# A change to a kernel

A Trainium2 kernel in raw Bass. Each change is traced through the code before it is run; then its result is given, and at the end why.

## The inputs

From the reference program:

~~~python
D_MODEL = 1024
BATCH = 1
SEQ = 1024
DEPTH = 1
DEC_BATCH = 8
DEC_SEQ = 4
PAST_LEN = 1024
PAGE_SIZE = 128
D_MIX = D_MODEL
D_A = D_MIX // 2
A_GROUPS = 8
A_GDIM = D_A // A_GROUPS
CHUNK = 128
D_B = D_MIX - D_A
NSA_HEADS = 8
HEAD_DIM = D_B // NSA_HEADS
NSA_KV_HEADS = 2
HPG = NSA_HEADS // NSA_KV_HEADS
KV_DIM = NSA_KV_HEADS * HEAD_DIM
CMP_LEN = 32
CMP_STRIDE = 16
CMP_HID = 2 * HEAD_DIM
SEL_BLOCK = 64
SEL_TOP = 16
WINDOW = 512
QBLOCK = 128
REL_BUCKETS = 32
REL_MAX_DIST = 128
MEM_LEN = 256
XA_HEADS = 4
XA_HEAD_DIM = D_MODEL // XA_HEADS
D_FF = 2816
CONV_W = 3
D_IN = 2 * D_A + D_B + 6 * KV_DIM + 3 * NSA_HEADS
NORM_EPS = 1e-6
NEG_INF = -1e30
FORCE_BONUS = 1e4
kernel_name = 'nsa_gmlp_hybrid_step'
~~~

The reference program's inputs, by name, type and shape:

~~~text
x_prompt: float32 [1, 1024, 1024]
x_sample: float32 [8, 4, 1024]
mem_prompt: float32 [1, 256, 1024]
cache_cmp_k: float32 [1, 80, 128, 2, 64]
cache_cmp_v: float32 [1, 80, 128, 2, 64]
cache_sel_k: float32 [1, 80, 128, 2, 64]
cache_sel_v: float32 [1, 80, 128, 2, 64]
cache_win_k: float32 [1, 8, 512, 2, 64]
cache_win_v: float32 [1, 8, 512, 2, 64]
cache_mem_k: float32 [1, 8, 256, 4, 256]
cache_mem_v: float32 [1, 8, 256, 4, 256]
state_conv: float32 [1, 8, 2, 2816]
page_table: int32 [8, 8]
g_mix: float32 [1, 1024]
w_in: float32 [1, 1024, 2328]
w_s: float32 [1, 8, 128, 128]
b_s: float32 [1, 8, 128]
ln_v_g: float32 [1, 512]
ln_v_b: float32 [1, 512]
w_cmp1_k: float32 [1, 32, 64, 128]
b_cmp1_k: float32 [1, 128]
w_cmp2_k: float32 [1, 128, 64]
b_cmp2_k: float32 [1, 64]
pe_cmp_k: float32 [1, 32, 64]
w_cmp1_v: float32 [1, 32, 64, 128]
b_cmp1_v: float32 [1, 128]
w_cmp2_v: float32 [1, 128, 64]
b_cmp2_v: float32 [1, 64]
pe_cmp_v: float32 [1, 32, 64]
rel_bias: float32 [32, 8]
g_a: float32 [1, 512]
g_b: float32 [1, 512]
w_o: float32 [1, 1024, 1024]
g_xa: float32 [1, 1024]
g_mem: float32 [1, 1024]
w_xq: float32 [1, 1024, 1024]
w_mk: float32 [1, 1024, 1024]
w_mv: float32 [1, 1024, 1024]
w_xo: float32 [1, 1024, 1024]
g_ffn: float32 [1, 1024]
w_up: float32 [1, 1024, 2816]
w_gate: float32 [1, 1024, 2816]
conv_w: float32 [1, 3, 2816]
conv_b: float32 [1, 2816]
w_down: float32 [1, 2816, 1024]
g_final: float32 [1024]
~~~

## The kernel

This version passes the check below. Parts that the changes do not touch are left out, as marked.

~~~python
import math
from contextlib import ExitStack
import numpy as np
import concourse.bass as bass
from concourse import mybir
F32 = mybir.dt.float32
F32R = mybir.dt.float32r
I32 = mybir.dt.int32
ALU = mybir.AluOpType
ACT = mybir.ActivationFunctionType
AX = mybir.AxisListType
P = 128
D = 1024
# ... lines 14 to 16 left out
T = SEQ + NS * TS
# ... lines 18 to 33 left out
FF = 2816
FC = FF // P
# ... lines 36 to 60 left out
    def __init__(self, nc, K, tag, x, gain, pieces, sq, root, bank, adds=3, chunks=KD):
        S = K.sem
        self.chunks, self.halves = chunks, chunks // 4
        self.nc, self.K, self.x, self.gain, self.pieces, self.sq, self.r, self.bank, self.adds = \
            nc, K, x, gain, pieces, sq, root, bank, adds
        self.squared, self.summed, self.total, self.std = (S(f"{tag}_{n}") for n in ("squares", "sums", "total", "std"))
# ... lines 67 to 93 left out
    def root(self, act, p, free=None):
# ... lines 95 to 113 left out
def gather(sp, K, half, name, first=0, count=NS // 2):
# ... lines 115 to 133 left out
def mixer_parts(nc):
    WR = TMW - 2 * DA
    with ExitStack() as mem:
        sb = lambda name, shape, side="left": mem.enter_context(nc.sbuf_tensor(name, shape, F32R, side=side))
# ... lines 138 to 148 left out
def output_parts(nc):
    with ExitStack() as mem:
        sb = lambda name, shape: mem.enter_context(nc.sbuf_tensor(name, shape, F32R))
        x3_high, x3_low = sb("out_x_high", [P, 4, T]), sb("out_x_low", [P, 4, T])
        sb("out_pad", [P, O_VT - 8 * T])
        w_high, w_low = sb("out_w_high", [P, 2, D]), sb("out_w_low", [P, 2, D])
    with ExitStack() as mem:
        mem.enter_context(nc.sbuf_tensor("first_pad", [P, 2 * KD * T], F32))
        first = mem.enter_context(nc.sbuf_tensor("first_xo", [P, 2, D], F32))
    return x3_high, x3_low, w_high, w_low, first
def mixer_inputs(nc, K, I, O):
# ... lines 160 to 191 left out
    f_high, f_low, done, taken, u_made = S("fm_w_high"), S("fm_w_low"), S("fm_product"), S("fm_taken"), S("u_made")
    oh_came, product, rows, stored = S("bias_came"), S("bias_product"), S("bias_rows"), S("bias_dram")
    cuts = [(a, min(a + 512, L)) for a in range(0, L, 512)]
    def landing(i):
# ... lines 196 to 563 left out
def compress_phase(nc, K, I, O):
# ... lines 565 to 573 left out
    first, hidden, second, out, biased = S("cmp_first"), S("cmp_hidden"), S("cmp_second"), S("cmp_out"), S("cmp_bias")
# ... lines 575 to 577 left out
    ones, sums = c[:, 168:169], [c[:, 320 + P * v:320 + P * (v + 1)] for v in range(2)]
# ... lines 579 to 717 left out
def sample_attention(nc, K, I):
# ... lines 719 to 733 left out
    came_c, zeroed, prep = K.sample_came, S("sa_zeroed"), S("sa_prep")
    pb, bias_done, scores, taken = S("sa_bias_product"), S("sa_bias"), S("sa_scores"), S("sa_scores_taken")
# ... lines 736 to 926 left out
def prompt_attention(nc, K, I):
    S = K.sem
    ar = K.big[:, O_HT:BIG]
    first = K.first_strips
# ... lines 931 to 940 left out
    turned, copied, pv, o_taken = S("pa_turned"), S("pa_turned_taken"), S("pa_pv"), S("pa_o_taken")
# ... lines 942 to 1113 left out
def mix_output(nc, K, I, O, mkt, mv, qx):
    S = K.sem
    M, FM = K.top[:, O_M:O_FM], K.top[:, O_FM:O_VT]
    in_high, in_low = K.mix_parts[0], K.mix_parts[1]
    x3_high, x3_low, w_high, w_low = K.out_parts[:4]
    xg = K.memory
    landing = [FM[:, 6336 + D * u:6336 + D * (u + 1)] for u in range(2)]
# ... lines 1121 to 1140 left out
    squared, summed, total, std, inverted = S("xa_squares"), S("xa_sums"), S("xa_total"), S("xa_std"), S("xa_inverted")
# ... lines 1142 to 1154 left out
    with nc.Block() as block:
# ... lines 1156 to 1175 left out
        def _(act):
# ... lines 1177 to 1188 left out
            def x_square(c):
# ... lines 1190 to 1192 left out
                nc.scalar.activation(x_sq[c % 2] if c else acc, K.XT[:, c, :], ACT.Square).then_inc(squared, 1)
            for s in range(STEPS + 2):
# ... lines 1195 to 1198 left out
                if s >= 2:
# ... lines 1200 to 1202 left out
                    nc.scalar.activation(in_high[:, k:k + 4, a:b], x[:, :, a:b], ACT.Copy).then_inc(ht_high, 1)
# ... lines 1204 to 1222 left out
            for p, (a, b) in enumerate(PIECES):
                act.wait_ge(total, p + 1)
# ... lines 1225 to 1228 left out
        def _(dve):
            def low_weights(n):
# ... lines 1231 to 1233 left out
                nc.vector.tensor_tensor(w_low[:, n % 2], landing[n % 2], w_high[:, n % 2], ALU.subtract).then_inc(w_made, 1)
            def x_lows(c):
                h, l = x_part(c)
                dve.wait_ge(x_high, c + 1)
                nc.vector.scalar_tensor_tensor(l, K.XT[:, c, :], K.gains[:, 2, c:c + 1], h, ALU.mult, ALU.subtract).then_inc(x_low, 1)
# ... lines 1239 to 1244 left out
            for s in range(STEPS + 2):
# ... lines 1246 to 1250 left out
                if s >= 2:
# ... lines 1252 to 1254 left out
                    nc.vector.tensor_tensor(in_low[:, k:k + 4, a:b], x[:, :, a:b], in_high[:, k:k + 4, a:b], ALU.subtract).then_inc(ht_low, 1)
# ... lines 1256 to 1264 left out
            for c in range(KD):
                for x, (a, b) in enumerate(PIECES):
                    dve.wait_ge(wo_done, 3 * c + x + 1)
                    nc.vector.tensor_tensor(K.XT[:, c, a:b], K.bank[BANKS[c % 2][x]][:, 0:b - a], K.XT[:, c, a:b], ALU.add).then_inc(added, 1)
# ... lines 1269 to 1290 left out
        def _(pe):
# ... lines 1292 to 1345 left out
            def spread(p):
# ... lines 1347 to 1350 left out
                nc.tensor.matmul(K.bank[4 + p % 2][:, 0:b - a], K.ones[:, :], acc[:, a:b], start=True, stop=True).then_inc(total, 1)
# ... lines 1352 to 1372 left out
class CrossSample:
    def __init__(self, K):
# ... lines 1375 to 1378 left out
        after = [slot(top, o) for o in (0, 2048, O_FM, O_FM + 2048)]
# ... lines 1380 to 1387 left out
        self.zeroed, self.q_ready = S("xs_zeroed"), S("xs_q")
# ... lines 1389 to 1392 left out
def cross_prompt(nc, K, I, qx, mkt, mv, sample):
# ... lines 1394 to 1400 left out
    turned, taken, pv, o_taken, vch = S("xp_turned"), S("xp_turned_taken"), S("xp_pv"), S("xp_o_taken"), S("xp_dve")
    with nc.Block() as block:
# ... lines 1403 to 1409 left out
        def _(pool):
            nc.gpsimd.memset(sample.qbd, 0.0).then_inc(sample.zeroed, 1)
        @block.tensor
        def _(pe):
# ... lines 1414 to 1422 left out
            def turn(t):
                pe.wait_ge(probs, t + 1)
                for b in range(2):
                    if t:
                        pe.wait_ge(taken, 2 * (t - 1) + b + 1)
# ... lines 1428 to 1431 left out
            def out(t):
                for b in range(2):
                    pe.wait_ge(taken, 2 * t + b + 1)
# ... lines 1435 to 1453 left out
        def _(dve):
# ... lines 1455 to 1471 left out
            dve.wait_ge(sample.zeroed, 1)
# ... lines 1473 to 1475 left out
            for t in range(n):
                for b in range(2):
# ... lines 1478 to 1480 left out
                    nc.vector.tensor_copy(pt[t % 2][:, 4 * b:4 * b + 4, :],
                                          K.bank[4 + b][:, :].rearrange("p (b n) -> p b n", b=4)).then_inc(taken, 1)
# ... lines 1483 to 1487 left out
        def _(act):
# ... lines 1489 to 1497 left out
            def out(t):
                for b in range(2):
                    act.wait_ge(pv, 2 * t + b + 1)
                    nc.scalar.activation(K.HT[:, 4 * b:4 * b + 4, t * P:(t + 1) * P],
                                         K.bank[6 + b][:, :].rearrange("p (c n) -> p c n", c=4), ACT.Copy).then_inc(o_taken, 1)
# ... lines 1503 to 1510 left out
def cross_sample(nc, K, I, sample, landing, w_came):
# ... lines 1512 to 1515 left out
    neg, exps, probs, turned, taken = S("xs_negmax"), S("xs_exp"), S("xs_probs"), S("xs_turned"), S("xs_turned_taken")
# ... lines 1517 to 1519 left out
    with nc.Block() as block:
        @block.sync
        def _(sp):
# ... lines 1523 to 1535 left out
            for c in range(2):
                sp.dma_start(landing[c], I["w_xo"][c]).then_inc(w_came[c], 16)
        @block.tensor
        def _(pe):
            pe.wait_ge(sample.q_ready, KD)
            for half in range(2):
# ... lines 1542 to 1556 left out
                pe.wait_ge(taken, half + 1)
# ... lines 1558 to 1572 left out
        def _(dve):
            link = Chain(dve, vch)
            def lows(first, last):
                for c in range(first, last):
                    dve.wait_ge(parted, c + 1)
                    nc.vector.tensor_tensor(low[:, c, 0:SEQ], K.HT[:, c, 0:SEQ], high[:, c, 0:SEQ], ALU.subtract)
            for half in range(2):
# ... lines 1580 to 1586 left out
                nc.vector.tensor_copy(pt, K.bank[1][:, 0:2 * P].rearrange("p (m r) -> p m r", m=2)).then_inc(taken, 1)
# ... lines 1588 to 1597 left out
        def _(act):
            for half in range(2):
# ... lines 1600 to 1604 left out
                for c in range(4 * half, 4 * half + 4):
                    nc.scalar.activation(high[:, c, 0:SEQ], K.HT[:, c, 0:SEQ], ACT.Copy).then_inc(parted, 1)
HALF, QUART = T // 2, T // 4
BLK = 4 * P
# ... lines 1609 to 1616 stand in the diff
    with ExitStack() as shown:
        b_plain = shown.enter_context(nc.sbuf_tensor("ff_in_plain", [P, KD * T], F32))
    high, low = sb("ff_in_high", [P, KD, T], F32R), sb("ff_in_low", [P, KD, T], F32R)
    landing = sb("ff_weights", [P, 2, D])
    mid = sb("ff_row", [P, 2704])
    w_high = sb("ff_weights_high", [P, 2, D], F32R)
    w_low = sb("ff_weights_low", [P, 2, D], F32R, side="right")
    state = sb("ff_state", [P, FC * 16], side="right")
    with ExitStack() as shown:
        t_plain = shown.enter_context(nc.sbuf_tensor("ff_sums_plain", [P, 4, 4, HALF], F32, side="right"))
        acts_plain = shown.enter_context(nc.sbuf_tensor("ff_acts_plain", [P, KD * T], F32, side="right"))
    t_low = sb("ff_sums_low", [P, 4, 4, HALF], F32R, side="right")
    t_high = sb("ff_sums_high", [P, 4, 4, HALF], F32R, side="right")
# ... lines 1630 to 1634 left out
    ext = mid[:, 0:1074]
    rows = [mid[:, 1074:1074 + T], x[:, 5120 + 2 * T:5120 + 3 * T]]
    root = [K.x_tail[:, 256:256 + HALF], mid[:, 2130:2130 + HALF]]
    co = mid[:, 2660:2704].rearrange("p (c n) -> p c n", c=FC)
    prev = state[:, 0:FC * 16].rearrange("p (c n) -> p c n", c=FC)
    cwb = K.x_tail[:, 800:800 + FC * 4].rearrange("p (c n) -> p c n", c=FC)
    es = ext[:, 1026:1074].rearrange("p (n q) -> p n q", n=NS)
    XR = t_plain[:, :, :, :].rearrange("p i k n -> p (i k n)").rearrange("p (c n) -> p c n", c=KD)
    flat = lambda a: a.rearrange("p k n -> p (k n)")
    th_flat = t_high[:, :, :, :].rearrange("p i k n -> p (i k n)")
# ... lines 1645 to 1648 left out
    for of, plain in ((th_flat, acts_plain), (high_flat, b_plain)):
        by = lambda a, o: a[:, o:o + 4 * T].rearrange("p (c n) -> p c n", c=4)
        acts.append((by(of, 0), by(of, 4 * T), by(plain, 4 * T)))
# ... lines 1652 to 1655 left out
    squared, summed, total, std, inverted = S("ffn_squares"), S("ffn_sums"), S("ffn_total"), S("ffn_std"), S("ffn_inverted")
    spilled, x_scaled = [S(f"ff_x_spilled{i}") for i in range(2)], S("ff_x_scaled")
    XB = KD // 2
    BANKS = [(0, 1, 2), (5, 6, 7)]
    w_split, low_done = ([S(f"ff_{s}_{y}") for s in ("up", "gate")] for y in ("high", "low"))
    t_sum, t_split, t_made, t_made_pool = S("ff_t_sum"), S("ff_t_high"), S("ff_t_low"), S("ff_t_low_pool")
    block_sum, block_high, block_low = S("ff_block_sum"), S("ff_block_high"), S("ff_block_low")
    small, zeroed = S("ff_small_came"), S("ff_zeroed")
    ended, copied, taken = S("ff_products"), S("ff_partial_copied"), S("ff_products_taken")
    scaled_up, conv_done, gelu_done, vch = S("ff_up_scaled"), S("ff_conv_done"), S("ff_gelu"), S("ff_dve")
    act_made, act_kept = S("ff_act"), [S(f"ff_act_kept{i}") for i in range(2)]
# ... lines 1667 to 1678 left out
    CL_ = FC - 1
    def slot_of(j):
        if j < 4:
            at = slice(BLK * (j % 2), BLK * (j % 2) + BLK)
            return w_high[:, j // 2, at], w_low[:, j // 2, at]
        o = 2 * BLK * (j - 4)
        return early[:, o:o + BLK], early[:, o + BLK:o + 2 * BLK]
    def moving(j):
        if j in (3, 2, 4, 5):
            i = {4: 0, 2: 1, 3: 2, 5: 3}[j]
            return t_high[:, i], t_low[:, i]
# ... lines 1690 to 1703 stand in the diff
        if b >= 40:
            o = 2 * BLK * (b - 40)
            return low_flat[:, o:o + BLK], low_flat[:, o + BLK:o + 2 * BLK]
        return slot_of(RING[b % 7])
    parts = [(p, c, c + (4 if p < E else 2)) for p in range(E + 1) for c in range(0, KD, 4 if p < E else 2)]
    LOADS = [(0, 0, 8)] + [(g, h, 4) for g in range(1, 6) for h in range(2)]
    with nc.Block() as block:
        @block.sync
        def _(sp):
            def spill(c):
                if c >= 2:
                    sp.wait_ge(x_scaled, c - 1)
                sp.wait_ge(added, 3 * (c + 1))
                sp.dma_start(K.x_dram[:, c, :], K.XT[:, c, :]).then_inc(spilled[c % 2], 16)
            def up_gate(c):
# ... lines 1719 to 1726 stand in the diff
                    sp.dma_start(landing[:, s], I[name][c]).then_inc(came[s], 16)
            def keep(c):
                sp.wait_ge(act_made, c + 1)
                sp.dma_start(K.acts_dram[c], rows[c % 2]).then_inc(act_kept[c % 2], 16)
            def load_acts(g):
# ... lines 1732 to 1734 left out
                if g == 1:
                    sp.wait_ge(ended, END1)
                elif g > 1:
                    sp.wait_ge(down_done, TILE * (g - 1))
                for c in range(a, b):
                    sp.wait_ge(act_kept[c % 2], 16 * (c // 2 + 1))
                    sp.dma_start(acts[g % 2][2][:, c - a, :], K.acts_dram[c]).then_inc(a_came[c - a], 16)
            def load_down(n):
                g, h, blocks = LOADS[n]
                if n:
                    sp.wait_ge(d_low, 8 + 4 * (n - 1))
                else:
                    sp.wait_ge(block_low, 7 * (FC - 2) + 2)
                src = I["w_down0"] if g == 0 else I["w_down"][g - 1][:, 2048 * h:2048 * h + 2048]
                sp.dma_start(flat(landing[:, :, :]), src).then_inc(d_came, 16)
            for n in range(2, 4):
                sp.wait_ge(low_done[n % 2], n // 2)
                sp.dma_start(landing[:, n % 2], I["w_xo"][n]).then_inc(came[n % 2], 16)
            for c in range(KD):
                n = c + 4
                if n < KD + 2:
                    sp.wait_ge(low_done[n % 2], n // 2)
                    of = I["w_xo"][n] if n < KD else I[("w_up", "w_gate")[n - KD]][0]
                    sp.dma_start(landing[:, n % 2], of).then_inc(came[n % 2], 16)
# ... lines 1759 to 1762 left out
            for c in range(1, CL_):
                up_gate(c + 1)
                keep(c - 1)
            for i in range(2):
                sp.wait_ge(spilled[i], 16 * XB)
            sp.wait_ge(ended, 2 + block_at(CL_ - 1, 6))
# ... lines 1769 to 1772 left out
            keep(CL_ - 1)
            load_acts(1)
            load_down(1)
            sp.wait_ge(conv_done, FC)
            sp.dma_start(O["conv_p"], co).then_inc(K.out_sem, 16)
            sp.dma_start(O["conv_s"], prev).then_inc(K.out_sem, 16)
            keep(CL_)
# ... lines 1780 to 1784 left out
            for n, (p, c, e) in enumerate(parts):
# ... lines 1786 to 1790 left out
        def _(pool):
            def first(s):
                pool.wait_ge(w_split[s], XB + 1)
                nc.gpsimd.tensor_tensor(w_low[:, s], landing[:, s], w_high[:, s], ALU.subtract).then_inc(low_done[s], 1)
            def t_part(n, i):
                pool.wait_ge(t_split, n)
                nc.gpsimd.tensor_tensor(t_low[:, i], t_plain[:, i], t_high[:, i], ALU.subtract).then_inc(t_made_pool, 1)
            def blocks(c):
                for j in range(7):
                    h, l = slot_of(j)
                    of = {0: landing[:, 0, 0:BLK], 1: landing[:, 0, BLK:D], 2: temp[1], 3: temp[2], 4: temp[0],
# ... lines 1802 to 1819 stand in the diff
                h, l = down_block(b)
                o = w * (b if g == 0 else b % 4)
                pool.wait_ge(d_split, b + 1)
                nc.gpsimd.tensor_tensor(l[:, 0:w], flat(landing[:, :, :])[:, o:o + w], h[:, 0:w], ALU.subtract).then_inc(d_low, 1)
        @block.tensor
        def _(pe):
            def plain(s, q, of, ks=range(KD)):
                a, b = ENDS[q]
                for k in ks:
                    ws = slice(k * P, (k + 1) * P)
                    for n, (wt, h) in enumerate(((w_high, high), (w_high, low), (w_low, high))):
                        last = nc.tensor.matmul(K.bank[of][:, 0:QUART], wt[:, s, ws], h[:, k, a:b],
                                                start=k + n == 0, stop=k == KD - 1 and n == 2)
                return last
            def product(c, j):
# ... lines 1835 to 1837 left out
                pe.wait_ge(block_low, block_at(c, j))
                for q in range(2):
                    for k in range(4):
                        ws = slice(k * P, (k + 1) * P)
                        for m, (wt, xs) in enumerate(((wh, xh), (wh, xl), (wl, xh))):
                            last = nc.tensor.matmul(K.bank[2 * slot + q][:, 0:QUART], wt[:, ws], xs[:, k, q * QUART:(q + 1) * QUART],
                                                    start=opens and k + m == 0, stop=k == 3 and m == 2,
# ... lines 1845 to 1873 stand in the diff
                product(c, 6)
            def down_tile(bank, piece, o, g, b):
                lo, hi = piece
# ... lines 1877 to 1879 left out
                for c in range(n):
                    ws = slice(c * P, (c + 1) * P)
                    for m, (wt, xs) in enumerate(((wh, ah), (wl, ah), (wh, al))):
# ... lines 1883 to 1885 left out
            def terms(bank, slot, p, k, xh, xl):
                a, b = PIECES[p]
                ws = slice(k * P, (k + 1) * P)
                for m, (wt, h) in enumerate(((w_high, xh), (w_high, xl), (w_low, xh))):
# ... lines 1890 to 1902 left out
            pe.wait_ge(low_done[0], XB + 1)
            pe.wait_ge(added, 3 * (KD - 1))
            for k in range(KD):
                pe.wait_ge(low_made, k + 1)
                for q in range(4):
                    last = plain(0, q, q, (k,))
            last.then_inc(ended, 1)
            pe.wait_ge(added, PRODUCTS)
            pe.wait_ge(summed, KD - 1)
            for q, (a, b) in enumerate(ENDS):
                nc.tensor.matmul(K.bank[4 + q][:, 0:QUART], K.ones[:, :], acc[:, a:b], start=True, stop=True).then_inc(total, 1)
            pe.wait_ge(low_done[1], XB + 1)
            for q in range(4):
# ... lines 1916 to 1925 stand in the diff
            last.then_inc(ended, 1)
            pe.wait_ge(block_low, block_at(CL_, 1))
            pe.wait_ge(taken, takes(CL_ - 1, 4))
# ... lines 1929 to 1935 stand in the diff
                    pe.wait_ge(d_low, 8 * g + o + 1)
                    for p in range(3):
                        n = g * TILE + o * 3 + p
                        if n == 4:
                            pe.wait_ge(act_made, FC)
# ... lines 1941 to 1943 left out
            pe.wait_ge(a_low, FC)
# ... lines 1945 to 1955 left out
            for n, c in enumerate((0, 4, 5, 6, 7)):
# ... lines 1957 to 1959 left out
            last.then_inc(norm.total, 1)
        @block.scalar
        def _(act):
            def weights(s):
                act.wait_ge(came[s], 16 * XB + 16)
                nc.scalar.activation(w_high[:, s], landing[:, s], ACT.Copy).then_inc(w_split[s], 1)
            def xo_weights(n):
                act.wait_ge(came[n % 2], 16 * (n // 2 + 1))
                nc.scalar.activation(w_high[:, n % 2], (first_xo if n < 2 else landing)[:, n % 2], ACT.Copy).then_inc(w_split[n % 2], 1)
            def scale(c):
                act.wait_ge(low_made, c + 1)
                act.wait_ge(spilled[c % 2], 16 * (c // 2 + 1))
                nc.scalar.activation(K.XT[:, c, :], K.XT[:, c, :], ACT.Copy, scale=K.gains[:, 4, c:c + 1]).then_inc(x_scaled, 1)
            def block_part(c, j):
                h, _ = slot_of(j)
                of = {0: landing[:, 0, 0:BLK], 1: landing[:, 0, BLK:D], 2: temp[1], 3: temp[2], 4: temp[0],
                      5: landing[:, 1, BLK:D], 6: temp[1]}[j]
# ... lines 1977 to 1992 stand in the diff
                nc.scalar.activation(rows[c % 2], rows[c % 2], ACT.Gelu_apprx_tanh).then_inc(gelu_done, 1)
            def down_weights(b):
                g = b // 8
# ... lines 1996 to 1998 left out
                if b < 3:
                    act.wait_ge(ended, 2 + block_at(CL_ - 1, 6))
                elif b < 7 or b == 40:
                    act.wait_ge(ended, END1)
                elif b < 40:
                    act.wait_ge(down_done, 3 * (b - 6))
                o = w * (b if g == 0 else b % 4)
                nc.scalar.activation(down_block(b)[0][:, 0:w], flat(landing[:, :, :])[:, o:o + w], ACT.Copy).then_inc(d_split, 1)
            def act_part(g):
                a, b = GROUPS_DOWN[g]
                for c in range(a, b):
                    act.wait_ge(a_came[c - a], 16 * (g + 1 if c - a < 2 else g))
                    nc.scalar.activation(acts[g % 2][0][:, c - a, :], acts[g % 2][2][:, c - a, :], ACT.Copy).then_inc(a_split, 1)
            xo_weights(0)
            nc.scalar.activation(xo_high[:, :, SEQ:T], K.HT[:, :, SEQ:T], ACT.Copy).then_inc(sample_high, 1)
            xo_weights(1)
            for c in range(KD):
# ... lines 2016 to 2021 left out
                if c > 1:
                    act.wait_ge(summed, c - 1)
                nc.scalar.activation(x_sq if c else acc, K.XT[:, c, :], ACT.Square).then_inc(squared, 1)
# ... lines 2025 to 2059 stand in the diff
                down_weights(b)
            gelu(CL_)
            for b in range(3, 8):
                down_weights(b)
# ... lines 2064 to 2067 left out
            for p, (a, b) in enumerate(ENDS[:E]):
# ... lines 2069 to 2073 left out
            act.wait_ge(norm.total, E)
# ... lines 2075 to 2079 left out
        def _(dve):
# ... lines 2081 to 2085 left out
            def xo_weights(n):
                dve.wait_ge(w_split[n % 2], n // 2 + 1)
                nc.vector.tensor_tensor(w_low[:, n % 2], (first_xo if n < 2 else landing)[:, n % 2], w_high[:, n % 2], ALU.subtract).then_inc(low_done[n % 2], 1)
            def low_part(c):
                dve.wait_ge(high_made, c + 1)
                nc.vector.scalar_tensor_tensor(low[:, c, :], K.XT[:, c, :], K.gains[:, 4, c:c + 1], high[:, c, :],
                                               ALU.mult, ALU.subtract).then_inc(low_made, 1)
            def t_part(n, i):
                dve.wait_ge(t_split, n)
                nc.vector.tensor_tensor(t_low[:, i], t_plain[:, i], t_high[:, i], ALU.subtract).then_inc(t_made, 1)
            def scale_up(c, second, of):
                if second:
                    nc.vector.tensor_tensor(ext[:, 2 + HALF:2 + SEQ], of[:, 0:SEQ - HALF], root[1][:, 0:SEQ - HALF], ALU.mult)
                    nc.vector.tensor_tensor(es[:, :, 2:6], of[:, SEQ - HALF:HALF].rearrange("p (n q) -> p n q", n=NS),
                                            root[1][:, SEQ - HALF:HALF].rearrange("p (n q) -> p n q", n=NS), ALU.mult).then_inc(scaled_up, 1)
                else:
                    nc.vector.tensor_tensor(ext[:, 2:2 + HALF], of, root[0], ALU.mult).then_inc(scaled_up, 1)
            def conv(c):
# ... lines 2104 to 2109 left out
                nc.vector.tensor_scalar(ct[:, 0:SEQ], ext[:, 0:SEQ], wt[0], wt[3], ALU.mult, ALU.add)
                link(nc.vector.tensor_scalar(cs, es[:, :, 0:4], wt[0], wt[3], ALU.mult, ALU.add))
                nc.vector.scalar_tensor_tensor(ct[:, 0:SEQ], ext[:, 1:SEQ + 1], wt[1], ct[:, 0:SEQ], ALU.mult, ALU.add)
                link(nc.vector.scalar_tensor_tensor(cs, es[:, :, 1:5], wt[1], cs, ALU.mult, ALU.add))
                nc.vector.tensor_copy(co[:, c, 0:2], ext[:, SEQ:SEQ + 2])
                nc.vector.tensor_copy(old, es[:, :, 4:6])
                nc.vector.scalar_tensor_tensor(ct[:, 0:SEQ], ext[:, 2:SEQ + 2], wt[2], ct[:, 0:SEQ], ALU.mult, ALU.add)
# ... lines 2117 to 2119 left out
            def gate(c, of=None):
                ct = rows[c % 2]
                dve.wait_ge(gelu_done, c + 1)
                for h in range(2):
                    last = nc.vector.tensor_tensor(ct[:, HALF * h:HALF * (h + 1)], ct[:, HALF * h:HALF * (h + 1)], root[h], ALU.mult)
# ... lines 2125 to 2134 stand in the diff
                    if h == 0:
                        nc.vector.tensor_tensor(two(ext[:, 2:2 + HALF]), slots[0], two(root[0]), ALU.mult).then_inc(taken, 1)
                    else:
                        nc.vector.tensor_tensor(ext[:, 2 + HALF:2 + HALF + QUART], K.bank[2][:, 0:QUART], root[1][:, 0:QUART], ALU.mult)
                        m = SEQ - HALF - QUART
# ... lines 2140 to 2149 stand in the diff
                dve.wait_ge(gelu_done, c + 1)
# ... lines 2151 to 2161 stand in the diff
                up1, up2, g1, g2 = landing[:, 0, 0:BLK], landing[:, 0, BLK:D], landing[:, 1, 0:BLK], landing[:, 1, BLK:D]
# ... lines 2163 to 2186 stand in the diff
                dve.wait_ge(ended, 2 + block_at(c, 4))
                dve.wait_ge(taken, takes(c, 1))
                nc.vector.tensor_tensor(two(gates[:, HALF:T]), slots[3], two(gates[:, HALF:T]), ALU.add).then_inc(taken, 1)
            def gate_first(c):
                dve.wait_ge(ended, 2 + block_at(c, 5))
                nc.vector.tensor_tensor(two(gates[:, 0:HALF]), slots[2], two(x2), ALU.add).then_inc(taken, 1)
            def second_up(c):
                dve.wait_ge(ended, 2 + block_at(c, 6))
# ... lines 2195 to 2201 stand in the diff
            nc.vector.tensor_tensor(xo_low[:, :, SEQ:T], K.HT[:, :, SEQ:T], xo_high[:, :, SEQ:T], ALU.subtract).then_inc(sample_low, 1)
            xo_weights(1)
            for c in range(KD):
                for p, (a, b) in enumerate(PIECES):
                    dve.wait_ge(xo_done, 3 * c + p + 1)
                    nc.vector.tensor_tensor(K.XT[:, c, a:b], K.bank[BANKS[c % 2][p]][:, 0:b - a], K.XT[:, c, a:b], ALU.add).then_inc(added, 1)
# ... lines 2208 to 2215 left out
            A, B = slice(0, HALF), slice(HALF, T)
            dve.wait_ge(x_scaled, 4)
            nc.vector.tensor_tensor(t_plain[:, 0], K.XT[:, 0:4, B], K.XT[:, 0:4, A], ALU.subtract).then_inc(t_sum, 1)
            dve.wait_ge(x_scaled, KD)
# ... lines 2220 to 2227 stand in the diff
            dve.wait_ge(inverted, 2)
# ... lines 2229 to 2254 stand in the diff
                a, b = GROUPS_DOWN[g]
                for c in range(a, b):
                    dve.wait_ge(a_split, c + 1)
                    nc.vector.tensor_tensor(acts[g % 2][1][:, c - a, :], acts[g % 2][2][:, c - a, :], acts[g % 2][0][:, c - a, :],
                                            ALU.subtract).then_inc(a_low, 1)
            act_part(0)
            plain_chunk(CL_)
            plain_gate(CL_)
# ... lines 2263 to 2283 left out
            for p, (a, b) in enumerate(ENDS):
# ... lines 2285 to 2305 left out
def program(nc, I, O):
    ctx = ExitStack()
    with ctx:
        K = Places()
        K.n_out, K.page_regs = 0, None
        first_part, K.sems = ExitStack(), []
# ... lines 2312 to 2314 left out
        K.sem = phase_sem
        sb = lambda name, shape, dt=F32: ctx.enter_context(nc.sbuf_tensor(name, shape, dt))
        K.ident = sb("ident", [P, P])
        K.ones = sb("ones", [P, P])
        K.gains = sb("gains", [P, 6, KD])
        K.GT = sb("gates_by_token", [P, TILES, 3 * H])
        K.GS = sb("gates_by_head", [P, H, TILES - 1, 3])
        K.stat = sb("stat", [P, 3, 3 * TILES])
        K.eps = sb("eps", [P, 1])
        K.rtok = K.stat[:, 0, 2 * TILES:3 * TILES]
        K.table = sb("table", [BUCKETS + 1, H])
        K.page_table = sb("pages", [1, NS * NPAGE], I32)
        K.n_pool = I["pool_sel"].shape[0]
        x_place, big_place, top_place = ExitStack(), ExitStack(), ExitStack()
        K.mix_parts = mixer_parts(nc)
        K.out_parts = output_parts(nc)
        x = x_place.enter_context(nc.sbuf_tensor("x", [P, TILES * D], F32, side="right"))
        K.big = big_place.enter_context(nc.sbuf_tensor("big", [P, BIG], F32, side="right"))
        K.top = top_place.enter_context(nc.sbuf_tensor("top", [P, TOP], F32))
        K.ps = ctx.enter_context(nc.psum_tensor("ps", [P, 8 * 512], F32))
        K.bank = [K.ps[:, 512 * b:512 * (b + 1)] for b in range(8)]
        K.XT = x[:, 0:KD * T].rearrange("p (c n) -> p c n", c=KD)
        K.HT = K.big[:, O_HT:O_W].rearrange("p (k n) -> p k n", k=KD)
        K.x_all = x
        K.U = K.top[:, O_M:O_M + 4 * T].rearrange("p (c n) -> p c n", c=4)
        K.V = K.top[:, O_M + TILES * DA:O_FM].rearrange("p (t n) -> p t n", t=TILES)
        K.BT = K.top[:, O_M + TILES * DA:O_M + TILES * DA + 4 * T].rearrange("p (c n) -> p c n", c=4)
        K.FM = K.top[:, O_FM:O_VT].rearrange("p (c n) -> p c n", c=8)
        K.VT = K.top[:, O_VT:O_TMP].rearrange("p (t n) -> p t n", t=TILES)
        cp = K.top[:, O_CP:TOP]
        K.KCP, K.VCP = cp[:, 0:63], cp[:, 64:192]
        K.KCS = cp[:, 192:696].rearrange("p (n c) -> p n c", n=NS)
        K.VCS = cp[:, 696:1720].rearrange("p (n c) -> p n c", n=NS)
        K.vec_dram = nc.dram_tensor("bias_rows", [H, VECS + VECW], F32).ap()
        K.x_dram = nc.dram_tensor("residual_kept", [P, KD, T], F32).ap()
        K.acts_dram = nc.dram_tensor("activations_kept", [FC, P, T], F32).ap()
        K.gates_dram = nc.dram_tensor("sample_gates", [SROWS, 3 * H], F32).ap()
        K.out_sem, K.gates_sem, K.wtm_sem, K.gating_sem, K.x_came = (
            ctx.enter_context(nc.semaphore(name)) for name in
            ("outputs_written", "gates_in_dram", "token_major_weights", "gating_operands", "x_came_again"))
        K.slots = [x[:, 0:8192], K.big[:, O_HT:O_HT + 8192]]
        K.slots_came = [K.sem(f"pages_half{i}") for i in range(2)]
# ... lines 2357 to 2359 left out
        K.sample_small = (e[:, 0:128], e[:, 128:256], e[:, 256:384].rearrange("p (h n) -> p h n", h=2), e[:, 384:401],
                          e[:, 402:406], e[:, 408:416], e[:, 416:422].rearrange("p (h b) -> p h b", h=2), e[:, 424:438])
        K.cmp_small = ([c[:, 64 * v:64 * (v + 1)] for v in range(2)], [c[:, 128 + 16 * v:144 + 16 * v] for v in range(2)],
                       c[:, 160:162], c[:, 162:163], c[:, 192:320], c[:, 164:166])
        K.cmp_came = K.sem("compress_operands")
        K.cmp_w1 = [a.rearrange("p (q h) -> p q h", h=P) for a in (t, K.big[:, O_HT + 10240:O_HT + 12288])]
        K.cmp_w1_came = [K.sem(f"cmp_w{v}_came") for v in range(2)]
        K.sample_came = K.sem("sample_operands")
        K.sample_o = K.big[:, BIG - 256:BIG].rearrange("p (h n) -> p h n", h=2)
        K.memory = K.top[:, O_FM + 4 * T:O_FM + 4 * T + KD * MEM].rearrange("p (c n) -> p c n", c=KD)
        K.memory_std = x[:, KD * T:KD * T + MEM]
        K.mem_first, K.mem_first_came = K.big[:, BIG - D:BIG], ctx.enter_context(nc.semaphore("mem_first_came"))
        K.first_strips = ([x[:, STRS * g:STRS * (g + 1)] for g in range(2)],
                          [x[:, 2 * STRS + STRW * g:2 * STRS + STRW * (g + 1)] for g in range(2)], K.sem("pa_strip0"))
        K.pools = {"cmp": I["pool_cmp"], "sel": I["pool_sel"]}
        K.windows = [(K.V[:, 0:4, :], K.V[:, 4:8, :]),
                     tuple(K.big[:, O_HT + 8192 + 2048 * i:O_HT + 10240 + 2048 * i].rearrange("p (n t) -> p n t", n=4) for i in range(2))]
        K.windows_came = [K.sem(f"windows{i}") for i in range(2)]
# ... lines 2378 to 2409 left out
        landing = [K.out_parts[4][:, c] for c in range(2)]
        w_came = [K.sem(f"ff_{x}_came") for x in ("up", "gate")]
        cross_prompt(nc, K, I, qx, mkt, mv, sample)
        cross_sample(nc, K, I, sample, landing, w_came)
# ... lines 2414 to 2460 left out
def kernel(**inputs):
# ... lines 2462 to 2470 left out
    down = x["w_down"][0].reshape(FC, P, KD, P)
    L = {
# ... lines 2473 to 2506 left out
        "conv_prev": x["state_conv"][0].transpose(2, 0, 1).reshape(FC, P, NS * 2).transpose(1, 0, 2),
# ... lines 2508 to 2543 left out
~~~

## The check

Each version is built for the chip and then run in the instruction-level simulator with its race detector on. The run must end, and the outputs must be finite and agree with the reference within bounds. A version can fail by a data race, a semaphore race, a deadlock, NaN or inf, wrong values, a read of memory that it has not written, or a refusal by the build. The simulator fills memory that was never written with NaN and refuses most reads of bytes that still belong to an earlier tile. The race detector takes semaphore waits and drains, with what follows from them, as order. Queue order serves between TensorE's matmuls and transposes, except in the row-tile case below; on another engine it does not order a compute instruction's write after an earlier compute instruction's read, whatever the distance. It also counts as data races, when nothing orders them, two engines on one PSUM bank and 32-partition quadrant, reads included; two matmuls from different row tiles of one tiling mode into one bank and quadrant; and two Pool instructions in which different Q7 cores both read or both write the same 16 partitions, the cores being counted from each operand's start partition. A wait on an engine's compute instruction covers its earlier compute instructions. Most reads of SBUF or PSUM bytes last written under another tensor's name are refused, padding included.

## Change 1, to the kernel above

~~~diff
--- before.py
+++ after.py
@@ -1609,8 +1609,11 @@
 STEPS = [(0, True), (1, True), (0, False), (2, True), (3, True), (2, False), (3, False)]
 GROUPS_DOWN = [(0, 2), (2, 6), (6, 10), (10, 14), (14, 18), (18, 22)]
 ENDS = [(x, x + T // 4) for x in range(0, T, T // 4)]
+F0 = 2
 def block_at(c, j):
-    return 7 * (c - 1) + j + 1
+    return 2 * (c - 1) + j + 1 if c < F0 else 2 * (F0 - 1) + 7 * (c - F0) + j + 1
+def ended_at(c, j):
+    return j + 1 if c == 0 else 2 + block_at(c, j)
 def cross_output_and_ffn(nc, K, I, O, came, mem):
     S = K.sem
     sb = lambda name, shape, dt=F32, **side: mem.enter_context(nc.sbuf_tensor(name, shape, dt, **side))
@@ -1690,14 +1693,15 @@
         k, n = {0: (0, 0), 1: (4, 0), 6: (4, HALF)}[j]
         return high[:, k:k + 4, n:n + HALF], low[:, k:k + 4, n:n + HALF]
     def free(c, j):
-        if c == 1:
-            return 2 if j in (2, 3) else 1
+        if c < F0:
+            return ended_at(c - 1, j)
+        if c == F0:
+            return ended_at(F0 - 1, 1 if j in (2, 3) else 0)
         if c < CL_:
-            return 2 + block_at(c - 1, j)
-        return 2 + block_at(CL_ - 1, 1 if j == 0 else 3)
+            return ended_at(c - 1, j)
+        return ended_at(CL_ - 1, 1 if j == 0 else 3)
     def takes(c, i):
-        return 3 + 5 * (c - 1) + i + 1
-    TAKEN_UP = takes(CL_, 1)
+        return 3 * c + i + 1 if c < F0 else 3 * F0 + 5 * (c - F0) + i + 1
     END1 = 2 + block_at(CL_, 1)
     RING = (4, 5, 6, 0, 1, 2, 3)
     def down_block(b):
@@ -1719,8 +1723,10 @@
                 for s, name in enumerate(("w_up", "w_gate")):
                     if c == 1:
                         sp.wait_ge(low_done[s], XB + 1)
+                    elif c <= F0:
+                        sp.wait_ge(block_low, block_at(c - 1, s))
                     elif s == 0:
-                        sp.wait_ge(block_sum, 4 * (c - 1))
+                        sp.wait_ge(block_sum, 4 * (c - F0))
                         sp.wait_ge(block_low, block_at(c - 1, 1))
                     else:
                         sp.wait_ge(block_low, block_at(c - 1, 5))
@@ -1802,18 +1808,22 @@
                           5: landing[:, 1, BLK:D], 6: temp[1]}[j]
                     pool.wait_ge(block_high, block_at(c, j))
                     nc.gpsimd.tensor_tensor(l, of, h, ALU.subtract).then_inc(block_low, 1)
+            def plain(c, s):
+                pool.wait_ge(block_high, block_at(c, s))
+                nc.gpsimd.tensor_tensor(w_low[:, s], landing[:, s], w_high[:, s], ALU.subtract).then_inc(block_low, 1)
             first(0)
             first(1)
+            pool.wait_ge(total, 4)
+            nc.gpsimd.memset(ext[:, 0:2], 0.0).then_inc(zeroed, 1)
+            plain(1, 0)
             pool.wait_ge(t_sum, 3)
             t_part(1, 0)
-            pool.wait_ge(total, 4)
-            nc.gpsimd.memset(ext[:, 0:2], 0.0).then_inc(zeroed, 1)
+            plain(1, 1)
             t_part(4, 3)
-            for c in range(1, CL_):
+            for c in range(F0, CL_):
                 blocks(c)
             for s in range(2):
-                pool.wait_ge(block_high, block_at(CL_, s))
-                nc.gpsimd.tensor_tensor(w_low[:, s], landing[:, s], w_high[:, s], ALU.subtract).then_inc(block_low, 1)
+                plain(CL_, s)
             for b in range(48):
                 g = b // 8
                 w = P * (2 if g == 0 else 4)
@@ -1845,29 +1855,29 @@
                                                     skip_group_check=not opens)
                 last.then_inc(ended, 1)
             def chunk(c):
-                if c == 1:
-                    pe.wait_ge(taken, 1)
+                if c == F0:
+                    pe.wait_ge(taken, takes(c - 1, 0))
                 else:
-                    pe.wait_ge(copied, 2 * (c - 1))
+                    pe.wait_ge(copied, 2 * (c - F0))
                 product(c, 0)
-                pe.wait_ge(taken, 2 if c == 1 else takes(c - 1, 0))
+                pe.wait_ge(taken, takes(c - 1, 1 if c == F0 else 0))
                 product(c, 1)
-                pe.wait_ge(copied, 2 * c - 1)
-                if c == 1:
+                pe.wait_ge(copied, 2 * (c - F0) + 1)
+                if c == F0:
                     pe.wait_ge(t_made, 1)
                 product(c, 2)
-                pe.wait_ge(taken, 3 if c == 1 else takes(c - 1, 3))
-                if c == 1:
+                pe.wait_ge(taken, takes(c - 1, 2 if c == F0 else 3))
+                if c == F0:
                     pe.wait_ge(t_made, 2)
                 product(c, 3)
-                if c > 1:
+                if c > F0:
                     pe.wait_ge(taken, takes(c - 1, 4))
                 else:
-                    pe.wait_ge(act_made, 1)
+                    pe.wait_ge(act_made, F0)
                     pe.wait_ge(t_made_pool, 1)
                 product(c, 4)
                 pe.wait_ge(taken, takes(c, 1))
-                if c == 1:
+                if c == F0:
                     pe.wait_ge(t_made_pool, 2)
                 product(c, 5)
                 pe.wait_ge(taken, takes(c, 2))
@@ -1916,10 +1926,22 @@
                 pe.wait_ge(std, q + 1)
                 last = plain(1, q, 4 + q)
             last.then_inc(ended, 1)
-            for c in range(1, CL_):
+            for c in range(1, F0):
+                pe.wait_ge(block_low, block_at(c, 0))
+                for q in range(4):
+                    if q % 2 == 0:
+                        pe.wait_ge(taken, takes(c - 1, q // 2))
+                    last = plain(0, q, q)
+                last.then_inc(ended, 1)
+                pe.wait_ge(block_low, block_at(c, 1))
+                pe.wait_ge(act_made, c)
+                for q in range(4):
+                    last = plain(1, q, 4 + q)
+                last.then_inc(ended, 1)
+            for c in range(F0, CL_):
                 chunk(c)
             pe.wait_ge(block_low, block_at(CL_, 0))
-            pe.wait_ge(copied, 2 * (CL_ - 1))
+            pe.wait_ge(copied, 2 * (CL_ - F0))
             pe.wait_ge(taken, takes(CL_ - 1, 0))
             for q in range(4):
                 last = plain(0, q, q)
@@ -1929,7 +1951,7 @@
             for q in range(4):
                 last = plain(1, q, 4 + q)
             last.then_inc(ended, 1)
-            pe.wait_ge(taken, TAKEN_UP)
+            pe.wait_ge(taken, takes(CL_, 1))
             for g in range(5):
                 pe.wait_ge(a_low, GROUPS_DOWN[g][1])
                 for o in range(KD):
@@ -1977,16 +1999,23 @@
                 if j in (0, 1, 5):
                     act.wait_ge(came[j // 5], 16 * (XB + c + 1))
                 else:
-                    act.wait_ge(block_sum, 4 * (c - 1) + {4: 1, 2: 2, 3: 3, 6: 4}[j])
+                    act.wait_ge(block_sum, 4 * (c - F0) + {4: 1, 2: 2, 3: 3, 6: 4}[j])
                 act.wait_ge(ended, free(c, j))
                 nc.scalar.activation(h, of, ACT.Copy).then_inc(block_high, 1)
+            def plain_weights(c, s):
+                act.wait_ge(came[s], 16 * (XB + c + 1))
+                act.wait_ge(ended, free(c, s))
+                nc.scalar.activation(w_high[:, s], landing[:, s], ACT.Copy).then_inc(block_high, 1)
+            def t_part(i):
+                act.wait_ge(t_sum, (1, 3, 2, 4)[i])
+                nc.scalar.activation(t_high[:, i], t_plain[:, i], ACT.Copy).then_inc(t_split, 1)
             def partial(c, i):
                 act.wait_ge(ended, 2 + block_at(c, 2 * i))
                 if i == 0:
-                    if c > 1:
-                        act.wait_ge(scaled_up, 2 * c - 3)
-                elif c > 1:
-                    act.wait_ge(scaled_up, 2 * c - 2)
+                    if c > F0:
+                        act.wait_ge(scaled_up, 2 * (c - F0) - 1)
+                elif c > F0:
+                    act.wait_ge(scaled_up, 2 * (c - F0))
                 nc.scalar.activation(two(x1 if i == 0 else x2), slots[0], ACT.Copy).then_inc(copied, 1)
             def gelu(c):
                 act.wait_ge(conv_done, c + 1)
@@ -2025,35 +2054,39 @@
                 nc.scalar.activation(high[:, c, :], K.XT[:, c, :], ACT.Copy, scale=K.gains[:, 4, c:c + 1]).then_inc(high_made, 1)
                 if c:
                     scale(c - 1)
-            act.wait_ge(t_sum, 1)
-            nc.scalar.activation(t_high[:, 0], t_plain[:, 0], ACT.Copy).then_inc(t_split, 1)
+            t_part(0)
             scale(KD - 1)
-            for n, i in enumerate((2, 1, 3)):
-                act.wait_ge(t_sum, n + 2)
-                nc.scalar.activation(t_high[:, i], t_plain[:, i], ACT.Copy).then_inc(t_split, 1)
             for q, (a, b) in enumerate(ENDS):
                 act.wait_ge(total, q + 1)
                 nc.scalar.activation(root[q // 2][:, (q % 2) * QUART:(q % 2 + 1) * QUART], K.bank[4 + q][:, 0:QUART], ACT.Sqrt,
                                      bias=K.eps[:, 0:1], scale=1.0 / D).then_inc(std, 1)
-            block_part(1, 0)
-            block_part(1, 1)
+            plain_weights(1, 0)
+            t_part(2)
+            t_part(1)
+            plain_weights(1, 1)
             gelu(0)
+            t_part(3)
+            block_part(F0, 0)
+            block_part(F0, 1)
+            gelu(1)
             for j in range(2, 6):
-                block_part(1, j)
-            for c in range(1, CL_):
+                block_part(F0, j)
+            for c in range(F0, CL_):
                 block_part(c, 6)
                 partial(c, 0)
-                if c > 1:
+                if c > F0:
                     gelu(c - 1)
+                if c + 1 < CL_:
+                    block_part(c + 1, 0)
+                    block_part(c + 1, 1)
+                else:
+                    plain_weights(CL_, 0)
                 partial(c, 1)
                 if c + 1 < CL_:
-                    for j in range(6):
+                    for j in range(2, 6):
                         block_part(c + 1, j)
                 else:
-                    for s in range(2):
-                        act.wait_ge(came[s], 16 * (XB + CL_ + 1))
-                        act.wait_ge(ended, free(CL_, s))
-                        nc.scalar.activation(w_high[:, s], landing[:, s], ACT.Copy).then_inc(block_high, 1)
+                    plain_weights(CL_, 1)
             gelu(CL_ - 1)
             act_part(0)
             for b in range(3):
@@ -2125,10 +2158,9 @@
                 link(last)
                 nc.vector.tensor_tensor(ct, ct, gates, ALU.mult).then_inc(act_made, 1)
             def plain_chunk(c):
-                first = 0 if c == 0 else block_at(c, 0) + 1
                 ct = rows[c % 2]
                 before(c)
-                dve.wait_ge(ended, first + 1)
+                dve.wait_ge(ended, ended_at(c, 0))
                 for h in range(2):
                     o = HALF * h
                     n = HALF if h == 0 else SEQ - HALF
@@ -2140,10 +2172,7 @@
                         nc.vector.tensor_tensor(ext[:, 2 + HALF + QUART:2 + SEQ], K.bank[3][:, 0:m], root[1][:, QUART:QUART + m], ALU.mult)
                         nc.vector.tensor_tensor(es[:, :, 2:6], K.bank[3][:, m:QUART].rearrange("p (n q) -> p n q", n=NS),
                                                 root[1][:, QUART + m:HALF].rearrange("p (n q) -> p n q", n=NS), ALU.mult).then_inc(taken, 1)
-                if c == 0:
-                    dve.wait_ge(taken, 2)
-                else:
-                    dve.wait_ge(taken, TAKEN_UP)
+                dve.wait_ge(taken, takes(c, 1))
                 conv(c)
             def plain_gate(c):
                 ct = rows[c % 2]
@@ -2151,11 +2180,11 @@
                 for h in range(2):
                     last = nc.vector.tensor_tensor(ct[:, HALF * h:HALF * (h + 1)], ct[:, HALF * h:HALF * (h + 1)], root[h], ALU.mult)
                 link(last)
-                dve.wait_ge(ended, 2 if c == 0 else END1)
+                dve.wait_ge(ended, ended_at(c, 1))
                 for h in range(2):
                     a = ct[:, HALF * h:HALF * (h + 1)]
                     last = nc.vector.tensor_tensor(two(a), two(a), slots[2 + h], ALU.mult)
-                    if c == 0 and h == 0:
+                    if c < F0 and h == 0:
                         last.then_inc(taken, 1)
                 last.then_inc(act_made, 1)
             def sums(c, which):
@@ -2163,24 +2192,26 @@
                 if which == 0:
                     for s in range(2):
                         dve.wait_ge(came[s], 16 * (XB + c + 1))
-                    if c > 1:
+                    if c > F0:
                         dve.wait_ge(block_low, block_at(c - 1, 6))
                     nc.vector.tensor_tensor(temp[0], g1, g2, ALU.add).then_inc(block_sum, 1)
-                    dve.wait_ge(block_sum, 4 * (c - 1) + 1)
+                elif which == 1:
+                    dve.wait_ge(block_sum, 4 * (c - F0) + 1)
                     nc.vector.tensor_tensor(temp[1], temp[0], up1, ALU.subtract).then_inc(block_sum, 1)
+                elif which == 2:
                     nc.vector.tensor_tensor(temp[2], up1, g1, ALU.subtract).then_inc(block_sum, 1)
                 else:
                     dve.wait_ge(block_low, block_at(c, 2))
                     nc.vector.tensor_tensor(temp[1], up2, temp[1], ALU.subtract).then_inc(block_sum, 1)
             def first_up(c):
                 dve.wait_ge(ended, 2 + block_at(c, 1))
-                dve.wait_ge(copied, 2 * c - 1)
+                dve.wait_ge(copied, 2 * (c - F0) + 1)
                 nc.vector.tensor_tensor(two(x1), slots[1], two(x1), ALU.add).then_inc(taken, 1)
                 dve.wait_ge(taken, takes(c, 0))
                 scale_up(c, 0, x1)
             def gate_third(c):
                 dve.wait_ge(ended, 2 + block_at(c, 3))
-                dve.wait_ge(copied, 2 * c)
+                dve.wait_ge(copied, 2 * (c - F0) + 2)
                 dve.wait_ge(act_made, c)
                 nc.vector.tensor_tensor(two(gates[:, HALF:T]), slots[2], two(x2), ALU.add).then_inc(taken, 1)
             def gate_second(c):
@@ -2195,7 +2226,7 @@
                 nc.vector.tensor_tensor(two(x2), slots[3], two(x2), ALU.add).then_inc(taken, 1)
                 dve.wait_ge(taken, takes(c, 4))
                 scale_up(c, 1, x2)
-                dve.wait_ge(scaled_up, 2 * c)
+                dve.wait_ge(scaled_up, 2 * (c - F0) + 2)
                 conv(c)
             xo_weights(0)
             dve.wait_ge(sample_high, 1)
@@ -2220,8 +2251,6 @@
             nc.vector.tensor_tensor(t_plain[:, 2], K.XT[:, 4:8, B], K.XT[:, 0:4, B], ALU.subtract).then_inc(t_sum, 1)
             dve.wait_ge(t_sum, 1)
             nc.vector.tensor_tensor(t_plain[:, 1], K.XT[:, 4:8, B], t_plain[:, 0], ALU.subtract).then_inc(t_sum, 1)
-            dve.wait_ge(t_sum, 3)
-            nc.vector.tensor_tensor(t_plain[:, 3], K.XT[:, 4:8, A], t_plain[:, 1], ALU.subtract).then_inc(t_sum, 1)
             dve.wait_ge(std, 4)
             for h in range(2):
                 nc.vector.reciprocal(root[h], root[h]).then_inc(inverted, 1)
@@ -2229,26 +2258,36 @@
             dve.wait_ge(small, 32)
             dve.wait_ge(zeroed, 1)
             plain_chunk(0)
+            dve.wait_ge(t_sum, 3)
+            nc.vector.tensor_tensor(t_plain[:, 3], K.XT[:, 4:8, A], t_plain[:, 1], ALU.subtract).then_inc(t_sum, 1)
+            plain_gate(0)
             dve.wait_ge(t_sum, 4)
             t_part(3, 1)
             t_part(2, 2)
-            sums(1, 0)
-            plain_gate(0)
-            sums(1, 1)
-            for c in range(1, CL_):
-                if c > 1:
+            plain_chunk(1)
+            for i in range(3):
+                sums(F0, i)
+            plain_gate(1)
+            sums(F0, 3)
+            for c in range(F0, CL_):
+                more = c + 1 < CL_
+                if c > F0:
                     second_up(c - 1)
                 before(c)
                 first_up(c)
-                if c > 1:
+                if c > F0:
                     gate(c - 1)
-                if c + 1 < CL_:
+                if more:
                     sums(c + 1, 0)
                 gate_third(c)
-                if c + 1 < CL_:
+                if more:
                     sums(c + 1, 1)
                 gate_second(c)
+                if more:
+                    sums(c + 1, 2)
                 gate_first(c)
+                if more:
+                    sums(c + 1, 3)
             second_up(CL_ - 1)
             gate(CL_ - 1)
             def act_part(g):
~~~

### Trace

1. The diff, hunk by hunk.
- `F0 = 2`, a new `block_at`, `ended_at`: chunk 1 becomes a plain chunk (2 products), and chunks 2..20 are seven-product chunks (CL_ = 21).
- `free`, `takes`: new thresholds on `ended` and `taken`; `TAKEN_UP` goes.
- SP `up_gate`: weights for c <= F0 wait on `block_low`.
- Pool: `plain(c, s)`, memset moved up, `plain(1, 0/1)` interleaved with `t_part`.
- PE: new plain loop for c = 1; `chunk` waits renumbered.
- ACT: `plain_weights`, `t_part`, reordered queue; `block_part(c+1, 0/1)` moved before `partial(c, 1)`.
- DVE: `sums` split in four; `t_plain[:, 3]` moved after `plain_chunk(0)`; `plain_chunk(1)`, `plain_gate(1)` added; sums interleaved.

2. Counter values. `block_at(1,0)`=1, `(1,1)`=2, `(2,0)`=3, `(2,6)`=9, `(20,6)`=2+126+7=135, `(21,0)`=136, `(21,1)`=137. `ended_at(0,j)`=1,2; `(1,0)`=3, `(1,1)`=4; `(2,0)`=5. PE increments `ended` twice for chunk 0, twice for chunk 1, then seven each: these agree. END1 = 139, and PE's last two plain products give 138 and 139.
SP's first `load_down` waits `block_low >= 7 * (FC - 2) + 2` = 142, in a line printed outside any hunk: `sp.wait_ge(block_low, 7 * (FC - 2) + 2)`. FC = 22, so this is 7*20+2 = 142.

3. Question: how high does `block_low` go now? Pool increments it in `plain(1,0)`, `plain(1,1)` (2), in `blocks(c)` for c = 2..20, 19*7 = 133, giving 135, and in `plain(CL_, s)` twice, giving 137. `first` increments `low_done`, `t_part` increments `t_made_pool`, and the down part increments `d_low`. DVE printed lines never increment `block_low`. Before the change the total was 7*20 + 2 = 142, exactly the constant. Now the maximum is 137, five fewer.

4. Is the waiting line executed? `load_down(n)` has `if n:` waiting on `d_low`, `else:` the 142 wait. n = 0 must be loaded by someone: LOADS[0] = (0, 0, 8). The call `load_down(0)` lies among left-out lines 1769 to 1772, after the wait on `ended`, since `load_down(1)` follows `load_acts(1)`. Those left-out lines are unchanged. ACT `down_weights` reads `flat(landing)` for g = 0 with w = 256 and b = 0..7, filling 2048 columns, so the group 0 weights do come through `d_came`, which only `load_down` increments. `load_down(1)` waits `d_low >= 8`, which needs Pool's down work on `d_split`, which needs ACT's `down_weights(0..7)`. Those need the load of n = 0. So SP stands at `block_low >= 142` for ever.

5. Could the diff have moved that line? The hunks printed are whole, and the one touching SP is only `up_gate` at old line 1719. The load_down text is context outside every hunk, so it stays as it reads. `FC` is `FF // P` = 2816/128 = 22. No later increments exist on `block_low`: Pool's remaining work waits on `d_split`, which waits on `d_came`. The cycle holds: SP waits Pool's count, which has already ended at 137.

6. The rest, briefly. SP `up_gate(2)`: c <= F0, waits `block_low` 1 and 2 for landing 0 and 1: Pool's plain reads are done, and ACT's earlier reads precede Pool's through `block_high`. `up_gate(3)`: `block_sum >= 4` and `block_low >= block_at(2,1)` = 4; four sums of chunk 2 make 4. These agree.

7. DVE/ACT cross-waits at the start. ACT: `plain_weights(1,0)` waits `ended >= ended_at(0,0)` = 1; `t_part(2)` waits `t_sum` 2, `t_part(1)` waits 3. DVE makes three sums before `plain_chunk(0)`. ACT `plain_weights(1,1)` waits `ended` 2, which PE gives after `std`. `gelu(0)` waits `conv_done` 1. `t_part(3)` waits `t_sum` 4, made after `plain_chunk(0)`. DVE then runs `plain_gate(0)` on `gelu_done` 1: no cycle. DVE's `t_part(3,1)` waits `t_split` 3, ACT's third, i = 1: it agrees. `t_part(2,2)` is i = 2, the second. Pool's `t_part(4,3)` agrees.

8. PE chunk 1: up product into banks 0..3 waits `taken >= 1` for q = 0 and 2 at q = 2; gate banks 4..7 wait `act_made >= 1`. `taken` counts for chunk 0: two up takes and one at `plain_gate` h = 0, so takes(1,0) = 4. Chunk F0 waits takes(1,0) = 4, takes(1,1) = 5, takes(1,2) = 6. takes(2,0) = 7. All match.
ACT `block_part(2,0)` waits `free(2,0)` = `ended_at(1,0)` = 3, and `block_part(2,2)` waits 4: w_high[:,1] is freed by the gate product.

9. `sums(2,0)` waits `came[s]` for chunk 2, loaded on `block_low` 2, before Pool's later `blocks`. Pool `plain(1,1)` precedes `t_part(4,3)`, and nothing there needs DVE's `sums(2, i)`. In the steady part, `sums(c+1,0)` waits `came` for c+1, loaded after `block_low >= block_at(c,5)`; Pool's block (c,5) needs ACT `block_part(c,5)`, queued before `partial(c,0)`. ACT `block_part(c+1,0)` before `partial(c,1)` waits `ended >= ended_at(c,0)` and `came`, also met. `sums(c+1,3)` waits `block_low >= block_at(c+1,2)`, with ACT `block_part(c+1,2)` after `partial(c,1)`, which waits `ended` for (c,2) and `scaled_up >= 2(c-F0)`, made before. `block_part(c+1,2)` waits product (c,2) only. No cycle appears there.

10. Weighing. The schedules through chunk 20 close on the printed lines. The wait for `block_low >= 142` in `load_down` cannot be met, since the highest reachable count is 137, on every schedule. The left-out call of `load_down(0)` is implied by ACT's use of `d_came`-fed weights and by the `else` branch. The forecast is a hang in SP before the first down weights, with ACT, Pool and PE waiting behind it.

Verdict before the run: it deadlocks (chance of passing: 3 in 100).

### Result

The version deadlocked.

~~~text
DeadlockException: Deadlock detected!
simulate(): machine quiescent with 54 timeline(s) still parked — deadlock:
  core 0 I-10327: parked on SemWait { wait: SyncWait { sync_type: semaphore, id: 125, ant_name: Some("ff_down_high_made"), wait_mode: sem_ge_imm, wait_value: Some(1), wait_reg: None }, receive_overhead_ns: 35 }
  core 0 I-15099: parked on SemWait { wait: SyncWait { sync_type: semaphore, id: 124, ant_name: Some("ff_down_low_made"), wait_mode: sem_ge_imm, wait_value: Some(1), wait_reg: None }, receive_overhead_ns: 29 }
[cut]
~~~

## Trying a fix

Steps 2 to 4 found this fault: `load_down` waits for 142 where `block_low` ends at 137. The two printed waits, for 1 on `ff_down_high_made` and 1 on `ff_down_low_made`, are `d_split` and `d_low` starved behind it. The wait needs the renumbered last count, `block_at(CL_, 1)`.

~~~diff
--- before.py
+++ after.py
@@ -1751,5 +1751,5 @@
                     sp.wait_ge(d_low, 8 + 4 * (n - 1))
                 else:
-                    sp.wait_ge(block_low, 7 * (FC - 2) + 2)
+                    sp.wait_ge(block_low, block_at(CL_, 1))
                 src = I["w_down0"] if g == 0 else I["w_down"][g - 1][:, 2048 * h:2048 * h + 2048]
                 sp.dma_start(flat(landing[:, :, :]), src).then_inc(d_came, 16)
~~~

`block_at(CL_, 1)` is 137, the count of Pool's last `plain(CL_, 1)`, so the wait can end and still protects `landing` until both last weight chunks are split. Other printed counts agree: `block_sum` reaches 76 and `taken` 103. The remaining risk is a left-out line with an old count, or a race in the down part that the deadlock hid; the printed orders make either less likely. Chance of passing: 83 in 100.

The patched version passed the check.

The pass confirms that 142 was the fault and that 137 is reached; it was a simulator run, and the patched version was not run on a chip. The patch cures the fault: it asks for the last count, adds no order beyond the design, and gives up no overlap and no part of the change. The forecast's remaining risk, an old count in a left-out line or a hidden race, did not show in this check. The lines that define `d_split` and `d_low` are left out, so their match to the two printed semaphore names is inferred from the names and from the waits for 1 in Pool and PE.

## Why change 1 failed

A `wait_ge` above the highest count that its semaphore reaches never passes; the rule follows from the code. Before the change the literal equalled that count: 7 × 20 + 2 = 142, with seven products for each of chunks 1 to 20 and two for the last. The Trainium skill's page on debugging hangs lists unsatisfiable semaphore waits as a cause, so a chip would hang too (not run).

The trace in hindsight. The forecast was right, by the true cause. Steps 3 to 5 decided it.

Two side claims are false. Step 1 says "weights for c <= F0 wait on `block_low`", but c = 1 still waits on `low_done`, so c = 2 alone takes the new branch. Step 9 says "`block_part(c+1,2)` waits product (c,2) only", but it also waits for `block_sum` at 4 × (c + 1 - F0) + 2.

Step 4 placed the `load_down(0)` call in left-out lines. The patched version changes only that function's first wait and passes, which bears the call out. For this check the pass also settles the other renumbered waits in steps 6 to 9.

To carry over. When a change alters how often a semaphore is incremented, search for every wait on it, including literals such as `7 * (FC - 2) + 2` outside the edited hunks, and compare each with the new total.
